# A change to a kernel

A Trainium2 kernel in raw Bass. Each change is traced through the code before it is run; then its result is given, and at the end why.

## The inputs

From the reference program:

~~~python
D_MODEL = 1024
BATCH = 1
SEQ = 256
DEPTH = 2
CHUNK = 64
HEAD_DIM = 64
ATT_HEADS = 8
ATT_KV_HEADS = 2
ATT_GROUP = ATT_HEADS // ATT_KV_HEADS
WINDOW = 128
WIN_CHUNKS = WINDOW // CHUNK
RET_HEADS = 4
RET_QK_DIM = 64
RET_V_DIM = 128
D_ATT = ATT_HEADS * HEAD_DIM
D_KV = ATT_KV_HEADS * HEAD_DIM
D_RQK = RET_HEADS * RET_QK_DIM
D_RET = RET_HEADS * RET_V_DIM
D_MIX = D_ATT + D_RET
D_IN = D_ATT + 2 * D_KV + 2 * D_RQK + 2 * D_RET
SPLIT_POINTS = [D_ATT, D_ATT + D_KV, D_ATT + 2 * D_KV, D_ATT + 2 * D_KV + D_RQK,
                D_ATT + 2 * D_KV + 2 * D_RQK, D_ATT + 2 * D_KV + 2 * D_RQK + D_RET]
N_BUCKETS = 32
MAX_DISTANCE = 128
D_FF = 2816
N_EXPERTS = 8
TOP_K = 2
N_DENSE = (DEPTH + 1) // 2
N_MOE = DEPTH // 2
EPS = 1e-6
NEG = -1e30
kernel_name = "hybrid_swa_sink_retention_moe_block"
f32 = jnp.float32
_drawn_inputs = setup_inputs
def setup_inputs(seed: int = 0) -> dict:
    key = jax.random.key(seed)
    ks = jax.random.split(key, 16)
    nrm = lambda k, shape, scale: jax.random.normal(k, shape, f32) * scale
    return {
        "x": nrm(ks[0], (BATCH, SEQ, D_MODEL), 1.0),
        "ln_mix": 1.0 + nrm(ks[1], (DEPTH, D_MODEL), 0.02),
        "w_in": nrm(ks[2], (DEPTH, D_MODEL, D_IN), D_MODEL ** -0.5),
        "w_out": nrm(ks[3], (DEPTH, D_MIX, D_MODEL), D_MIX ** -0.5),
        "rel_bias_table": nrm(ks[4], (N_BUCKETS, ATT_HEADS), 0.5),
        "sinks": nrm(ks[5], (DEPTH, ATT_HEADS), 1.0),
        "ln_ffn": 1.0 + nrm(ks[6], (DEPTH, D_MODEL), 0.02),
        "ffn_w_gate": nrm(ks[7], (N_DENSE, D_MODEL, D_FF), D_MODEL ** -0.5),
        "ffn_w_up": nrm(ks[8], (N_DENSE, D_MODEL, D_FF), D_MODEL ** -0.5),
        "ffn_w_down": nrm(ks[9], (N_DENSE, D_FF, D_MODEL), D_FF ** -0.5),
        "router_w": nrm(ks[10], (N_MOE, D_MODEL, N_EXPERTS), D_MODEL ** -0.5),
        "exp_w_gate": nrm(ks[11], (N_MOE, N_EXPERTS, D_MODEL, D_FF), D_MODEL ** -0.5),
        "exp_w_up": nrm(ks[12], (N_MOE, N_EXPERTS, D_MODEL, D_FF), D_MODEL ** -0.5),
        "exp_w_down": nrm(ks[13], (N_MOE, N_EXPERTS, D_FF, D_MODEL), D_FF ** -0.5),
        "ln_final": 1.0 + nrm(ks[14], (D_MODEL,), 0.02),
    }
def setup_inputs(seed=0):
    import zlib
    import numpy as np
    out = dict(_drawn_inputs(seed))
    spreads = {}
    factors = {'sinks': 3.158, 'ln_final': 2.878}
    for name, (base, spread) in spreads.items():
        noise = np.random.default_rng([zlib.crc32(name.encode()), seed]).standard_normal(out[name].shape)
        drawn = base * np.exp(spread * noise) if base else spread * noise
        out[name] = __import__('jax').numpy.asarray(drawn.astype(out[name].dtype))
    for name, factor in factors.items():
        out[name] = (out[name] * factor).astype(out[name].dtype)
    return out
~~~

## The kernel

This version passes the check below. Parts that the changes do not touch are left out, as marked.

~~~python
from contextlib import ExitStack
import numpy as np
import concourse.bass as bass
from concourse import mybir
F32 = mybir.dt.float32
F32R = mybir.dt.float32r
I32 = mybir.dt.int32
ALU = mybir.AluOpType
ACT = mybir.ActivationFunctionType
AX = mybir.AxisListType.X
P = 128
SEQ, D_MODEL, DEPTH = 256, 1024, 2
TT = SEQ // P
DK = D_MODEL // P
CHUNK, HEAD_DIM = 64, 64
NCH = SEQ // CHUNK
ATT_HEADS, KV_HEADS = 8, 2
PAIRS = ATT_HEADS // 2
RET_HEADS, RET_V = 4, 128
D_ATT = ATT_HEADS * HEAD_DIM
D_IN = 2304
COL_K, COL_V = 512, 640
COL_RQ, COL_RV, COL_RG = 768, 1280, 1792
N_BUCKETS, MAX_DISTANCE = 32, 128
D_FF = 2816
N_EXPERTS = 8
EPS = 1e-6
NEG = -1e30
REL = 192
UNIT = 2048
ALIGN = 512
PIECE = UNIT // 2
RING = 11
HIGHS, LOWS = 6, 3
IN_N = 256
IN_UNITS = D_IN // IN_N
OUT_UNITS = DK // 2
FC = 256
NJ = D_FF // FC
FT = D_FF // P
GU_UNITS = 2 * NJ
DOWN_UNITS = FT // 2
FFN_UNITS = GU_UNITS + DOWN_UNITS
FFN_PIECES = 2 * FFN_UNITS
GU_PIECES = 2 * GU_UNITS
MIX_UNITS = IN_UNITS + OUT_UNITS
MIX_PIECES = 2 * MIX_UNITS
FRONT_UNITS = 2 * MIX_UNITS + FFN_UNITS
FRONT_PIECES = 2 * FRONT_UNITS
IN_PIECES = 2 * IN_UNITS
PROB_TURN, RET_TURN, ATT_OUT, RET_OUT, YR_TURN = 12, 13, 14, 17, 20
RET_SCORE = {15: (0, 1), 16: (2, 3)}
SPREAD_BANKS = (4, 5, 2, 3)
C_ID, C_IOTA, C_TRI, C_ONE, C_DEC = 0, 128, 256, 384, 512
C_COS = C_DEC + RET_HEADS * 256
C_SIN = C_COS + TT * 64
C_RANK = C_SIN + TT * 64
C_FOLD = C_RANK + TT * N_EXPERTS
C_ALL = C_FOLD + N_EXPERTS
CHOSEN = 1000.0
def by_pool(p):
    return p % 4 == 3 and p < FRONT_PIECES - 2 * RING
def lows(p):
    return [sum(by_pool(q) == b for q in range(p + 1)) for b in (False, True)]
def constants():
# ... lines 66 to 68 left out
    c[:, C_IOTA:C_IOTA + P] = CHOSEN + n[None, :]
    c[:, C_TRI:C_TRI + P] = n[:, None] < n[None, :]
    c[:, C_ONE:C_ONE + P] = 1.0
    c[0:2 * N_EXPERTS, C_FOLD:C_FOLD + N_EXPERTS] = np.tile(np.eye(N_EXPERTS), (2, 1))
    diff = np.arange(256)[None, :] - n[:, None]
    for h in range(RET_HEADS):
        gamma = 1.0 - 2.0 ** (-5.0 - h)
# ... lines 76 to 79 left out
    sign = np.tile([-1.0, 1.0], 32)
# ... lines 81 to 86 left out
def bucket_rows():
    rel = np.arange(REL) - 127
    half = N_BUCKETS // 2
    exact = half // 2
    dist = np.abs(rel)
    ratio = np.log(np.maximum(dist, 1).astype(np.float32) / np.float32(exact)).astype(np.float32)
    large = exact + (ratio / np.float32(np.log(MAX_DISTANCE / exact)) * np.float32(half - exact)).astype(np.int32)
    bucket = np.where(rel > 0, half, 0) + np.where(dist < exact, dist, np.minimum(large, half - 1))
    return (np.arange(N_BUCKETS)[:, None] == bucket[None, :]).astype(np.float32)
class Chain:
    def __init__(self, eng, sem):
        self.eng, self.sem, self.n = eng, sem, 0
    def __call__(self, ins):
        self.n += 1
        ins.then_inc(self.sem, 1)
        self.eng.wait_ge(self.sem, self.n)
    def also(self, ins):
        self.n += 1
        ins.then_inc(self.sem, 1)
def trunk(nc, x, ln_mix, w_in, w_out, rel_bias_table, sinks, ln_ffn, ffn_w_gate, ffn_w_up, ffn_w_down,
          router_w, exp_w_gate, exp_w_up, exp_w_down, ln_final, consts, buckets, out):
    with ExitStack() as ctx:
        def sb(name, shape, dt=F32):
            return ctx.enter_context(nc.sbuf_tensor(name, shape, dt))
        def sem(name):
            return ctx.enter_context(nc.semaphore(name))
        gain_col = sb("gain_col", [P, 4 * DK])
        cst = sb("cst", [P, C_ALL])
# ... lines 115 to 129 left out
        posx = sb("posx", [P, TT, 17])
        gatex = sb("gatex", [P, TT, 17])
        rstd_e = sb("rstd_e", [P, 1])
        table_first = sb("table_first", [P, 1])
        passes_i = sb("passes_i", [P, 1], I32)
        rw_sb = sb("rw_sb", [P, DK, N_EXPERTS])
        rw_parts = sb("rw_parts", [P, DK, 2 * N_EXPERTS], F32R)
        gap = (ALIGN - (nc.sbuf_base + 31) // 32 * 32 % ALIGN) % ALIGN
        if gap:
            sb("gap", [P, gap // 4])
# ... lines 140 to 143 left out
        aT_hi = sb("aT_hi", [P, DK, SEQ], F32R)
        aT_lo = sb("aT_lo", [P, DK, SEQ], F32R)
        arena = sb("arena", [P, 48640 // 4])
        base_of = nc.sbuf_base - 48640
        def at(name, offset, shape, dt=F32):
            return nc.alloc_sbuf_tensor_at(name, shape, dt, offset=base_of + offset)
        y = at("y", 0, [P, TT, D_MODEL])
        xg_hi = at("xg_hi", 0, [P, TT, D_MODEL], F32R)
        xg = at("xg", 18432, [P, TT, D_MODEL])
# ... lines 153 to 170 left out
        hdT_hi = at("hdT_hi", 0, [P, FT, SEQ], F32R)
        hdT_lo = at("hdT_lo", 22528, [P, FT, SEQ], F32R)
        hid_d = at("hid_d", 45056, [P, TT, FC])
        lgT = at("lgT", 16384, [2 * N_EXPERTS, SEQ])
        mask3 = at("mask3", 26688, [P, 3 * N_EXPERTS])
        gain = at("gain", 43008, [P, D_MODEL])
        rt = [at(f"rt{n}", 17408 + 64 * n, [P, TT, N_EXPERTS]) for n in range(5)]
        rc = [at(f"rc{n}", 17728 + 32 * n, [P, TT]) for n in range(9)]
        passes_f = at("passes_f", 18048, [P, 1])
        heT_hi = at("heT_hi", 8192, [P, FT, P], F32R)
        heT_lo = at("heT_lo", 19456, [P, FT, P], F32R)
        hid_e = at("hid_e", 30720, [P, 2, FC])
        pick = at("pick", 32768, [P, TT, P], F32R)
        put = at("put", 33792, [P, TT * P], F32R)
        oe_hi = at("oe_hi", 34816, [P, D_MODEL], F32R)
        oe_lo = at("oe_lo", 38912, [P, D_MODEL], F32R)
        psum = ctx.enter_context(nc.psum_tensor("psum", [P, 8, 512], F32))
        def bank(b):
            return psum[:, b, :]
        def turned(n, k):
            b = ((0, 1, 4, 5) if n == 2 else (0, 1, 2, 3))[k // 2]
            return psum[:, b, (k % 2) * SEQ:(k % 2 + 1) * SEQ]
        def gain_of(n, k):
            col = ((n % 2) * DEPTH + n // 2) * DK + k
            return gain_col[:, col:col + 1]
        def proj_bank(layer, u, t):
            return 4 + (2 * u + t + 2 * layer) % 4
        def xg_lo(t, k):
            return (aT_hi, aT_lo)[t][:, k, P:2 * P]
# ... lines 200 to 203 left out
        skew = nc.dram_tensor("skew", [ATT_HEADS, 64, REL], F32, kind="Internal").ap()
# ... lines 205 to 212 left out
        gain_landed, rw_landed = sem("gain_landed"), sem("rw_landed")
        sinks_landed, product_out = sem("sinks_landed"), sem("product_out")
        skew_written, bias_landed = sem("skew_written"), sem("bias_landed")
        rows_ready, rows_done, rows_out = sem("rows_ready"), sem("rows_done"), sem("rows_out")
        xg_made, xg_hi_made, xg_lo_made, router_done, lgT_out = (
            sem("xg_made"), sem("xg_hi_made"), sem("xg_lo_made"), sem("router_done"), sem("lgT_out"))
        squared, var_made, root_made = sem("squared"), sem("var_made"), sem("root_made")
        rstd_made = sem("rstd_made")
        h_turned, h_hi, h_lo = sem("h_turned"), sem("h_hi"), sem("h_lo")
# ... lines 222 to 231 left out
        x_added = sem("x_added")
        gate_made, hid_made = sem("gate_made"), sem("hid_made")
        hid_turned, hidT_hi, hidT_lo = sem("hid_turned"), sem("hidT_hi"), sem("hidT_lo")
        rw_split, logits_done, mask_made, e2_made = sem("rw_split"), sem("logits_done"), sem("mask_made"), sem("e2_made")
        gap_made, ranked, route_ready = sem("gap_made"), sem("ranked"), sem("route_ready")
        e_gate, e_hid = sem("e_gate"), sem("e_hid")
        e_turned, e_hi, e_lo = sem("e_turned"), sem("e_hi"), sem("e_lo")
        picked, gathered, g_hi, g_lo = sem("picked"), sem("gathered"), sem("g_hi"), sem("g_lo")
        pick_turned, put_ready = sem("pick_turned"), sem("put_ready")
        put_cleared = sem("put_cleared")
        oe_hi_made, oe_lo_made, spread = sem("oe_hi_made"), sem("oe_lo_made"), sem("spread")
        banks_cleared, rstd_gathered, rstd_e_made = sem("banks_cleared"), sem("rstd_gathered"), sem("rstd_e_made")
# ... lines 244 to 246 left out
        for layer in range(DEPTH):
# ... lines 248 to 252 left out
        def landed_by(kind):
            return 32 if kind == "gu" else 16
# ... lines 255 to 264 left out
        def wait_lows(eng, p):
            b = by_pool(p)
            eng.wait_ge((lo_vec, lo_pool)[b], lows(p)[b])
        assert FFN_UNITS % RING == 0
        assert FFN_PIECES % HIGHS == 0 and FFN_PIECES % LOWS == 0
        def high_slot(p):
            return w_hi[:, (p - FRONT_PIECES) % HIGHS, :]
        def low_slot(p):
            return w_lo[:, (p - FRONT_PIECES) % LOWS, :]
        def raw_piece(slot, half):
            return raw[:, slot, half * PIECE:(half + 1) * PIECE]
        def high_part(act, p):
            if p >= FRONT_PIECES:
                return
            if p == 0:
                act.wait_ge(first_landed, 16)
            elif p % 2 == 0 or p == 1:
                act.wait_ge(raw_landed[(p // 2) % RING], front_landed[p // 2])
            if p >= HIGHS:
                act.wait_ge(piece_used, p - HIGHS + 1)
            nc.scalar.activation(high_slot(p), raw_piece((p // 2) % RING, p % 2), ACT.Copy).then_inc(hi_made, 1)
        def low_part(eng, p, pool):
            if p >= FRONT_PIECES or by_pool(p) != pool:
                return
            eng.wait_ge(hi_made, p + 1)
            if p >= LOWS:
                eng.wait_ge(piece_used, p - LOWS + 1)
            eng.tensor_tensor(low_slot(p), raw_piece((p // 2) % RING, p % 2),
                              high_slot(p).bitcast(F32), ALU.subtract).then_inc((lo_vec, lo_pool)[pool], 1)
        def high_part_e(act, i, q):
            if q >= FFN_PIECES:
                return
            slot = e_slot[q // 2]
            if q % 2 == 0:
                act.wait_ge(raw_landed[slot], e_total[slot] * i + (front_total[slot] + e_landed[q // 2]))
            act.wait_ge(piece_used, FFN_PIECES * i + (FRONT_PIECES + q - HIGHS + 1))
            nc.scalar.activation(w_hi[:, q % HIGHS, :], raw_piece(slot, q % 2), ACT.Copy).then_inc(hi_made, 1)
        def low_part_e(eng, i, q):
            if q >= FFN_PIECES:
                return
            eng.wait_ge(hi_made, FFN_PIECES * i + (FRONT_PIECES + q + 1))
            eng.wait_ge(piece_used, FFN_PIECES * i + (FRONT_PIECES + q - LOWS + 1))
            eng.tensor_tensor(w_lo[:, q % LOWS, :], raw_piece(e_slot[q // 2], q % 2),
                              w_hi[:, q % HIGHS, :].bitcast(F32), ALU.subtract).then_inc(lo_vec, 1)
# ... lines 309 to 311 left out
            def load(kind, slot, u, gate, up, down):
                if kind == "gu":
                    j, half = u // 2, u % 2
                    dst = raw[:, slot, :].rearrange("p (k g n) -> p k g n", k=4, g=2)
                    for g, w in enumerate((gate, up)):
                        src = w[half * 4 * P:(half + 1) * 4 * P, j * FC:(j + 1) * FC]
                        sp.dma_start(dst[:, :, g, :], src.rearrange("(k p) n -> p k n", p=P)).then_inc(raw_landed[slot], 16)
                else:
                    dst = raw[:, slot, :].rearrange("p (k n) -> p k n", k=2)
                    src = down[u * 2 * P:(u + 1) * 2 * P, :]
                    sp.dma_start(dst, src.rearrange("(k p) n -> p k n", p=P)).then_inc(raw_landed[slot], 16)
            def load_x(h):
                cols = slice(512 * h, 512 * (h + 1))
                sp.dma_start(x_sb[:, :, cols], x[0, :, cols].rearrange("(t p) d -> p t d", p=P)).then_inc(x_landed[h], 16)
# ... lines 326 to 391 left out
        def _(pool):
# ... lines 393 to 417 left out
            for layer in range(DEPTH):
                for s in range(MIX_PIECES):
                    if layer == 0 and s == 3:
                        pool.dma_start(rw_sb[:], router_w[0].rearrange("(k p) e -> p k e", p=P)).then_inc(rw_landed, 16)
                    if s == 5:
                        pool.wait_ge(skew_written, 16)
# ... lines 424 to 439 left out
            pool.wait_ge(x_added, 12)
            for t in range(TT):
                pool.tensor_tensor(xg[:, t, :], x_sb[:, t, :], gain[:], ALU.mult).then_inc(xg_made, 1)
            pool.wait_ge(router_done, 1)
            for t in range(TT):
                pool.wait_ge(xg_hi_made, t + 1)
                pool.tensor_tensor((aT_hi, aT_lo)[t][:, :, P:2 * P], xg[:, t, :].rearrange("p (k d) -> p k d", d=P),
                                   xg_hi[:, t, :].bitcast(F32).rearrange("p (k d) -> p k d", d=P), ALU.subtract).then_inc(xg_lo_made, 1)
            pool.wait_ge(xg_made, TT)
            pool.dma_start(gain[:], ln_final.partition_broadcast(P)).then_inc(gain_landed, 16)
            pool.wait_ge(route_ready, 1)
            n = pool.value_load(passes_i[0:1, 0:1], min_val=1, max_val=2)
            pool.wait_ge(gain_landed, 32)
            pool.wait_ge(x_added, n * (4 * N_EXPERTS) + 14)
            pool.tensor_tensor(xg[:, 0, :], x_sb[:, 0, :], gain[:], ALU.mult).then_inc(xg_made, 1)
        @block.scalar
        def _(act):
            high = lambda p: high_part(act, p)
            act.dma_start(cst[:, 0:P], consts[:, 0:P]).then_inc(i_landed, 16)
            act.dma_start(gain_rows[2 * DK:4 * DK, :], ln_ffn.rearrange("l (k d) -> (l k) d", d=P)).then_inc(g_landed, 16)
            act.dma_start(bucket_sb[:], buckets).then_inc(t_landed, 16)
            def norm_squares(n):
                if n == 0:
                    for h in range(2):
                        act.wait_ge(x_landed[h], 16)
                elif n < 4:
                    act.wait_ge(x_added, 4 * n)
                for t in range(TT):
                    nc.scalar.activation(squares[:, t, :], x_sb[:, t, :], ACT.Square,
                                         accum_out=ssum[:, t:t + 1]).then_inc(squared, 1)
            def norm_root(n):
                act.wait_ge(var_made, n + 1)
                nc.scalar.activation(rstd[:, 1, :], rstd[:, 0, :], ACT.Sqrt).then_inc(root_made, 1)
            def turned_high(n, tiles=range(DK)):
                for k in tiles:
                    if k % 2 == 0:
                        act.wait_ge(h_turned, 4 * n + k // 2 + 1)
                    nc.scalar.activation(aT_hi[:, k, :], turned(n, k), ACT.Copy, scale=gain_of(n, k)).then_inc(h_hi, 1)
# ... lines 478 to 481 left out
            for layer in range(DEPTH):
# ... lines 483 to 499 left out
                for s in range(MIX_PIECES):
# ... lines 501 to 511 left out
                    if s == 6:
                        act.wait_ge(qk_turned, layer + 1)
                        nc.scalar.activation(q_att[:, :, 0:P], bank(0).rearrange("p (k t) -> p k t", k=4), ACT.Copy).then_inc(qk_ready, 1)
                        nc.scalar.activation(k_att[:], bank(2).rearrange("p (k t) -> p k t", k=2), ACT.Copy).then_inc(qk_ready, 1)
                    if s == 8:
                        act.wait_ge(max_ready, layer + 1)
# ... lines 518 to 523 left out
                    if s == PROB_TURN:
                        for c in (0, 1):
                            act.wait_ge(prob_turned, NCH * layer + c + 1)
                            nc.scalar.activation(probT[:, c, :], bank(c), ACT.Copy).then_inc(probT_act, 1)
                    if s == RET_TURN:
                        act.wait_ge(r_turned, 2 * layer + 1)
                        nc.scalar.activation(qk_ret[:, :, 0:P], bank(2).rearrange("p (k t) -> p k t", k=4), ACT.Copy).then_inc(r_ready, 1)
                    if s == 17:
                        act.wait_ge(piece_used, first + IN_PIECES)
                        act.wait_ge(att_done, layer + 1)
                        for t in range(TT):
                            nc.scalar.activation(aT_hi[:, 0:4, t * P:(t + 1) * P], bank(t).rearrange("p (k t) -> p k t", k=4),
                                                 ACT.Copy).then_inc(ya_hi, 1)
                    if layer == 0 and s == 21:
                        act.wait_ge(rw_landed, 16)
                        nc.scalar.activation(rw_parts[:, :, 0:N_EXPERTS], rw_sb[:], ACT.Copy).then_inc(rw_split, 1)
                    if s == 9:
                        high(first + 8 + HIGHS)
                    if s not in (8, MIX_PIECES - 1):
# ... lines 543 to 555 left out
                    if s == YR_TURN:
                        act.wait_ge(yr_turned, layer + 1)
                        for t in range(TT):
                            nc.scalar.activation(aT_hi[:, 4:8, t * P:(t + 1) * P], bank(t).rearrange("p (k t) -> p k t", k=4),
                                                 ACT.Copy).then_inc(yr_hi, 1)
                first += MIX_PIECES
                n = 2 * layer + 1
                turned_high(n, range(4))
                high(first - 1 + HIGHS)
                turned_high(n, range(4, DK))
                if layer == 1:
                    break
                norm_squares(n)
                norm_root(n)
                def dense_high(j):
                    act.wait_ge(hid_turned, j + 1)
                    nc.scalar.activation(hdT_hi[:, 2 * j:2 * j + 2, :], bank(4 + j % 2).rearrange("p (k t) -> p k t", k=2),
                                         ACT.Copy).then_inc(hidT_hi, 1)
                for s in range(FFN_PIECES):
                    j = s // 4
                    if s < GU_PIECES and s % 4 == 3:
                        act.wait_ge(rstd_made, n + 1)
                        for t in range(TT):
# ... lines 579 to 581 left out
                            nc.scalar.activation(hid_d[:, t, :], psum[:, (2 * j + t) % 4, 0:FC], ACT.Silu,
                                                 scale=rstd[:, 2, t:t + 1]).then_inc(gate_made, 1)
                    if s % 4 == 1 and 1 <= j <= NJ:
                        dense_high(j - 1)
                    if s < FFN_PIECES - 1:
                        high(first + s + HIGHS)
                first += FFN_PIECES
            norm_squares(3)
            norm_root(3)
            for t in range(TT):
                act.wait_ge(xg_made, t + 1)
                nc.scalar.activation(xg_hi[:, t, :], xg[:, t, :], ACT.Copy).then_inc(xg_hi_made, 1)
            act.wait_ge(gap_made, 1)
            nc.scalar.activation(rc[4][:], rc[3][:], ACT.Exp).then_inc(e2_made, 1)
            act.wait_ge(route_ready, 1)
            n_pass = act.value_load(passes_i[0:1, 0:1], min_val=1, max_val=2)
            def gather_high(i):
                for b in range(2):
                    act.wait_ge(gathered, 2 * i + (b + 1))
                    nc.scalar.activation(aT_hi[:, 4 * b:4 * b + 4, 0:P], bank(2 + b).rearrange("p (k t) -> p k t", k=4),
                                         ACT.Copy).then_inc(g_hi, 1)
            def output_high(i):
                act.wait_ge(piece_used, FFN_PIECES * i + FRONT_PIECES)
                for b in range(2):
                    nc.scalar.activation(oe_hi[:, 512 * b:512 * (b + 1)], bank(6 + b), ACT.Copy).then_inc(oe_hi_made, 1)
            with act.Fori(0, n_pass * N_EXPERTS) as i:
                nc.scalar.activation(table_first[:], ssum[:, 0:1], ACT.Silu)
# ... lines 609 to 643 left out
        def _(dve):
            link = Chain(dve, vec_links)
            low = lambda p: low_part(dve, p, False)
            def factor(var, root, scratch, fac):
                link(dve.reciprocal(fac, root))
                link(dve.tensor_tensor(scratch, fac, fac, ALU.mult))
                link(dve.tensor_tensor(scratch, scratch, var, ALU.mult))
                link(dve.tensor_scalar(scratch, scratch, -0.5, 1.5, ALU.mult, ALU.add))
                return dve.tensor_tensor(fac, fac, scratch, ALU.mult)
            def norm_var(n):
                dve.wait_ge(squared, TT * (n + 1))
                dve.tensor_scalar(rstd[:, 0, :], ssum[:], 1.0 / D_MODEL, EPS, ALU.mult, ALU.add).then_inc(var_made, 1)
            def norm_factor(n):
                dve.wait_ge(root_made, n + 1)
                factor(rstd[:, 0, :], rstd[:, 1, :], newton[:, 0, 0:2], rstd[:, 2, :]).then_inc(rstd_made, 1)
                dve.wait_ge(rstd_made, n + 1)
            def turned_low(n, tiles=range(DK)):
                for k in tiles:
                    dve.wait_ge(h_hi, DK * n + (k | 1) + 1)
                    dve.scalar_tensor_tensor(out=aT_lo[:, k, :], in0=turned(n, k), scalar=gain_of(n, k), in1=aT_hi[:, k, :].bitcast(F32),
                                             op0=ALU.mult, op1=ALU.subtract).then_inc(h_lo, 1)
            def add_to_x(n, banks, last):
                for half in range(2):
                    for t in range(TT):
                        if 2 * half + t < 3:
                            dve.wait_ge(product_out, 3 * n + 2 * half + t + 1)
                        else:
                            dve.wait_ge(piece_used, last + 1)
                        xs = x_sb[:, t, 512 * half:512 * (half + 1)]
                        dve.tensor_tensor(xs, bank(banks[2 * t + half]), xs, ALU.add).then_inc(x_added, 1)
# ... lines 674 to 677 left out
            for layer in range(DEPTH):
# ... lines 679 to 694 left out
                for s in range(MIX_PIECES):
                    if s < IN_PIECES and s % 2 == 1:
# ... lines 697 to 699 left out
                        if u == COL_K // IN_N:
                            keys = psum[:, proj_bank(layer, u, 1), 0:128].rearrange("p (h d) -> p h d", h=KV_HEADS)
                            for twice in range(2):
                                dve.tensor_scalar(k_twice[:, 1, :, twice, :], keys, rstd[:, 2, 1:2], None, ALU.mult).then_inc(k_doubled, 1)
                        dve.tensor_scalar(proj[:, 1, u * IN_N:(u + 1) * IN_N], psum[:, proj_bank(layer, u, 1), 0:IN_N],
                                          rstd[:, 2, 1:2], None, ALU.mult).then_inc(proj_vec, 1)
                    if layer == 0 and s == 21:
                        dve.wait_ge(rw_split, 1)
                        dve.tensor_tensor(rw_parts[:, :, N_EXPERTS:], rw_sb[:], rw_parts[:, :, 0:N_EXPERTS].bitcast(F32),
                                          ALU.subtract).then_inc(rw_split, 1)
                    if s == 6:
                        dve.wait_ge(qk_turned, layer + 1)
                        dve.tensor_copy(q_att[:, :, P:2 * P], bank(1).rearrange("p (k t) -> p k t", k=4)).then_inc(qk_ready, 1)
# ... lines 713 to 716 left out
                    if s == 7:
# ... lines 718 to 729 left out
                        link(dve.tensor_tensor(esink[:].rearrange("p (c k) -> p c k", c=NCH), sink, smax3, ALU.subtract))
                        dve.tensor_scalar(nmax[:], smax[:], -1.0, None, ALU.mult).then_inc(max_ready, 1)
                    if s == 10:
                        dve.wait_ge(exp_done, 17 * (layer + 1))
# ... lines 734 to 761 left out
                    if s == 17:
                        for t in range(TT):
                            dve.wait_ge(r_squared, TT * layer + t + 1)
                            link(dve.tensor_reduce(rsum[:, 4 * t:4 * t + 4], o_sq[:, t, :].rearrange("p (h e) -> p h e", e=RET_V), AX, ALU.add))
                        dve.tensor_scalar(rvar[:], rsum[:], 1.0 / RET_V, EPS, ALU.mult, ALU.add).then_inc(rvar_made, 1)
                        dve.wait_ge(swished, TT * (layer + 1))
                        for t in range(TT):
# ... lines 769 to 777 left out
                    if s == YR_TURN:
                        for t in range(TT):
                            dve.wait_ge(yr_hi, TT * layer + t + 1)
                            yr = slice(t * P, (t + 1) * P)
                            dve.tensor_tensor(aT_lo[:, 4:8, yr], bank(t).rearrange("p (k t) -> p k t", k=4),
                                              aT_hi[:, 4:8, yr].bitcast(F32), ALU.subtract).then_inc(yr_lo, 1)
                first += MIX_PIECES
                add_to_x(2 * layer, (4, 5, 6, 7), first - 1)
                turned_low(2 * layer + 1, range(4))
                low(first - 1 + LOWS)
                turned_low(2 * layer + 1, range(4, DK))
                if layer == 1:
                    break
                n = 1
                norm_var(n)
                norm_factor(n)
                for s in range(FFN_PIECES):
# ... lines 795 to 800 left out
                    if s % 4 == 1 and 1 <= j <= NJ:
                        dve.wait_ge(hidT_hi, j)
                        cols = slice(2 * (j - 1), 2 * j)
                        dve.tensor_tensor(hdT_lo[:, cols, :], bank(4 + (j - 1) % 2).rearrange("p (k t) -> p k t", k=2),
                                          hdT_hi[:, cols, :].bitcast(F32), ALU.subtract).then_inc(hidT_lo, 1)
                    if s < FFN_PIECES - 1:
                        low(first + s + LOWS)
                first += FFN_PIECES
                add_to_x(1, (6, 7, 2, 3), first - 1)
            link.also(dve.memset(mask3[:, 2 * N_EXPERTS:], 0.0))
            link.also(dve.memset(posx[:, :, 16:17], -1.0))
            link(dve.memset(gatex[:, :, 0:1], 0.0))
            dve.wait_ge(router_done, 1)
            dve.tensor_copy(lgT[:], psum[0:2 * N_EXPERTS, 6, 0:SEQ]).then_inc(lgT_out, 1)
            norm_var(3)
            dve.wait_ge(logits_done, 1)
            lg = psum[:, 4, 0:TT * N_EXPERTS].rearrange("p (t e) -> p t e", t=TT)
            order = cst[:, C_RANK:C_RANK + TT * N_EXPERTS].rearrange("p (t e) -> p t e", t=TT)
# ... lines 819 to 821 left out
            def wide(c):
                return c.unsqueeze(2).to_broadcast([P, TT, N_EXPERTS])
            def first_largest(values, top, hot):
                link(dve.tensor_reduce(top, values, AX, ALU.max))
                for t in range(TT):
                    step = link if t == TT - 1 else link.also
                    step(dve.scalar_tensor_tensor(out=tmp[:, t, :], in0=values[:, t, :], scalar=top[:, t:t + 1], in1=order[:, t, :],
                                                  op0=ALU.is_equal, op1=ALU.mult))
                link(dve.tensor_reduce(col, tmp, AX, ALU.max))
                link(dve.tensor_tensor(hot, tmp, wide(col), ALU.is_equal))
            first_largest(lg, top1, hot1)
            link(dve.scalar_tensor_tensor(out=rest, in0=hot1, scalar=-3e38, in1=lg, op0=ALU.mult, op1=ALU.add))
            first_largest(rest, top2, hot2)
            dve.tensor_tensor(mask, hot1, hot2, ALU.add).then_inc(mask_made, 1)
            link.also(dve.tensor_tensor(diff, top2, top1, ALU.subtract))
            norm_factor(3)
# ... lines 838 to 843 left out
            def mark_slots(i):
                for t in range(TT):
                    slot = posx[:, t, i:i + 1] if isinstance(i, int) else posx[:, t, bass.ds(i, 1)]
                    dve.tensor_scalar(pick[:, t, :], iota, slot, None, ALU.is_equal).then_inc(picked, 1)
            def gather_low(i, b):
                dve.wait_ge(g_hi, 2 * i + (b + 1))
                dve.tensor_tensor(aT_lo[:, 4 * b:4 * b + 4, 0:P], bank(2 + b).rearrange("p (k t) -> p k t", k=4),
                                  aT_hi[:, 4 * b:4 * b + 4, 0:P].bitcast(F32), ALU.subtract).then_inc(g_lo, 1)
            def rstd_low(i):
                dve.wait_ge(rstd_gathered, i + 1)
                dve.tensor_copy(rstd_e[:], psum[:, 5, 300:301]).then_inc(rstd_e_made, 1)
            def output_low(i):
                for b in range(2):
                    dve.wait_ge(oe_hi_made, 2 * i + (b + 1))
                    cols = slice(512 * b, 512 * (b + 1))
                    dve.tensor_tensor(oe_lo[:, cols], bank(6 + b), oe_hi[:, cols].bitcast(F32), ALU.subtract).then_inc(oe_lo_made, 1)
            def add_output(i):
                dve.wait_ge(x_added, 4 * i + 12)
                for t in range(TT):
                    for half in range(2):
                        dve.wait_ge(spread, 4 * i + (2 * t + half + 1))
                        xs = x_sb[:, t, 512 * half:512 * (half + 1)]
                        dve.scalar_tensor_tensor(out=xs, in0=bank(SPREAD_BANKS[2 * t + half]), scalar=gatex[:, t, bass.ds(i, 1)], in1=xs,
                                                 op0=ALU.mult, op1=ALU.add).then_inc(x_added, 1)
            mark_slots(0)
            link.also(dve.tensor_scalar(posx[:, :, 8:16], posx[:, :, 0:8], -float(P), None, ALU.add))
            link(dve.tensor_scalar(passes_f[:], passes_f[:], float(P), 1.0, ALU.is_gt, ALU.add))
            dve.tensor_copy(passes_i[:], passes_f[:]).then_inc(route_ready, 1)
            dve.wait_ge(e2_made, 1)
            link(dve.tensor_scalar(total, e2, 1.0, None, ALU.add))
            link(dve.reciprocal(part1, total))
            link(dve.tensor_tensor(part2, e2, part1, ALU.mult))
            link.also(dve.tensor_tensor(gates, hot1, wide(part1), ALU.mult))
            link(dve.tensor_tensor(tmp, hot2, wide(part2), ALU.mult))
            for r in range(2):
                link.also(dve.tensor_tensor(gatex[:, :, 8 * r + 1:8 * r + 9], gates, tmp, ALU.add))
            for b in range(2):
                dve.memset(oe_hi[:, 512 * b:512 * (b + 1)].bitcast(F32), 0.0).then_inc(put_cleared, 1)
            dve.memset(put[:].bitcast(F32), 0.0).then_inc(put_cleared, 1)
            dve.wait_ge(route_ready, 1)
            n_pass = dve.value_load(passes_i[0:1, 0:1], min_val=1, max_val=2)
            with dve.Fori(0, n_pass * N_EXPERTS) as i:
# ... lines 886 to 927 left out
        def _(pe):
            def turn(dst, src):
                return pe.matmul(dst, src, ident, is_transpose=True, start=True, stop=True, skip_group_check=True)
            def mm(dst, a, b, start, stop):
                return pe.matmul(dst, a, b, start=start, stop=stop, skip_group_check=True)
# ... lines 933 to 1133 left out
                                ins = turn(psum[:, 4 + (j - 1) % 2, col:col + P], hid_d[:, t, k * P:(k + 1) * P])
                        ins.then_inc(hid_turned, 1)
                first += FFN_PIECES
            pe.wait_ge(rw_split, 2)
            router = psum[0:2 * N_EXPERTS, 6, 0:SEQ]
            for k in range(DK):
                pe.wait_ge(h_hi, 3 * DK + k + 1)
                mm(router, rw_parts[:, k, :], aT_hi[:, k, :], k == 0, False)
                pe.wait_ge(h_lo, 3 * DK + k + 1)
                ins = mm(router, rw_parts[:, k, :], aT_lo[:, k, :], False, k == DK - 1)
            ins.then_inc(router_done, 1)
            pe.wait_ge(lgT_out, 1)
            pe.wait_ge(c_landed, 16)
            for t in range(TT):
                ins = mm(psum[:, 4, t * N_EXPERTS:(t + 1) * N_EXPERTS], lgT[:, t * P:(t + 1) * P],
                         cst[0:2 * N_EXPERTS, C_FOLD:C_FOLD + N_EXPERTS], True, True)
            ins.then_inc(logits_done, 1)
            pe.wait_ge(mask_made, 1)
            mm(psum[:, 5, 0:24], tri, mask3[:], True, False)
            mm(psum[:, 5, 8:24], ones, mask3[:, 0:16], False, False)
            mm(psum[:, 5, 16:24], ones, mask3[:, 0:8], False, True).then_inc(ranked, 1)
            def gather(count):
                pe.wait_ge(picked, count)
                for part in range(2):
                    for k in range(DK):
                        dst = psum[:, 2 + k // 4, (k % 4) * P:(k % 4 + 1) * P]
                        for t in range(TT):
                            tokens = xg_lo(t, k) if part else xg_hi[:, t, k * P:(k + 1) * P]
                            first_one, last_one = part == t == k % 4 == 0, part == t == 1 and k % 4 == 3
                            ins = mm(dst, tokens, pick[:, t, :], first_one, last_one)
                            if last_one:
                                ins.then_inc(gathered, 1)
                    if part == 0:
                        pe.wait_ge(xg_lo_made, TT)
                for t in range(TT):
                    ins = mm(psum[:, 5, 300:301], pick[:, t, :].bitcast(F32), rstd[:, 2, t:t + 1], t == 0, t == TT - 1)
                ins.then_inc(rstd_gathered, 1)
            def spread_out(i, final=False):
                if not final:
                    pe.wait_ge(rstd_e_made, i + 1)
                for t in range(TT):
                    for half in range(2):
                        if t == 0:
                            pe.wait_ge(oe_hi_made, 2 * i + (half + 1))
                            pe.wait_ge(oe_lo_made, 2 * i + (half + 1))
                        cols = slice(512 * half, 512 * (half + 1))
                        b = SPREAD_BANKS[2 * t + half]
                        mm(bank(b), put[:, t * P:(t + 1) * P], oe_hi[:, cols], True, False)
                        mm(bank(b), put[:, t * P:(t + 1) * P], oe_lo[:, cols], False, True).then_inc(spread, 1)
            pe.wait_ge(rstd_made, 4)
            pe.wait_ge(xg_hi_made, TT)
            gather(2)
            pe.wait_ge(put_cleared, 3)
            for b in range(2):
                ins = mm(bank(6 + b), put[:, 0:P], oe_hi[:, 512 * b:512 * (b + 1)], True, True)
            ins.then_inc(banks_cleared, 1)
            pe.wait_ge(route_ready, 1)
            n_pass = pe.value_load(passes_i[0:1, 0:1], min_val=1, max_val=2)
            with pe.Fori(0, n_pass * N_EXPERTS) as i:
# ... lines 1193 to 1238 left out
_INS = ["x", "ln_mix", "w_in", "w_out", "rel_bias_table", "sinks", "ln_ffn", "ffn_w_gate", "ffn_w_up", "ffn_w_down",
        "router_w", "exp_w_gate", "exp_w_up", "exp_w_down", "ln_final"]
def kernel(**inputs):
    import concourse.bacc as bacc
    from concourse.bass_utils import run_bass_kernel_spmd
    nc = bacc.Bacc("TRN2", target_bir_lowering=False, num_devices=1)
    arrays = {f"in_{name}": np.ascontiguousarray(inputs[name]) for name in _INS}
    arrays["const_tables"] = constants()
    arrays["const_buckets"] = bucket_rows()
    args = [nc.dram_tensor(name, a.shape, mybir.dt.from_np(a.dtype), kind="ExternalInput").ap() for name, a in arrays.items()]
    out = nc.dram_tensor("out", (1, SEQ, D_MODEL), F32, kind="ExternalOutput").ap()
    trunk(nc, *args, out)
    r = run_bass_kernel_spmd(nc, [arrays], core_ids=[0])
    return r.results[0]["out"]
~~~

## The check

Each version is built for the chip and then run in the instruction-level simulator with its race detector on. The run must end, and the outputs must be finite and agree with the reference within bounds. A version can fail by a data race, a semaphore race, a deadlock, NaN or inf, wrong values, a read of memory that it has not written, or a refusal by the build. The simulator fills memory that was never written with NaN and refuses most reads of bytes that still belong to an earlier tile. The race detector takes semaphore waits and drains, with what follows from them, as order. Queue order serves between TensorE's matmuls and transposes, except in the row-tile case below; on another engine it does not order a compute instruction's write after an earlier compute instruction's read, whatever the distance. It also counts as data races, when nothing orders them, two engines on one PSUM bank and 32-partition quadrant, reads included; two matmuls from different row tiles of one tiling mode into one bank and quadrant; and two Pool instructions in which different Q7 cores both read or both write the same 16 partitions, the cores being counted from each operand's start partition. A wait on an engine's compute instruction covers its earlier compute instructions. Most reads of SBUF or PSUM bytes last written under another tensor's name are refused, padding included.

## Change 1, to the kernel above

~~~diff
--- before.py
+++ after.py
@@ -55,8 +55,7 @@
 C_COS = C_DEC + RET_HEADS * 256
 C_SIN = C_COS + TT * 64
 C_RANK = C_SIN + TT * 64
-C_FOLD = C_RANK + TT * N_EXPERTS
-C_ALL = C_FOLD + N_EXPERTS
+C_ALL = C_RANK + TT * N_EXPERTS
 CHOSEN = 1000.0
 def by_pool(p):
     return p % 4 == 3 and p < FRONT_PIECES - 2 * RING
@@ -69,7 +68,6 @@
     c[:, C_IOTA:C_IOTA + P] = CHOSEN + n[None, :]
     c[:, C_TRI:C_TRI + P] = n[:, None] < n[None, :]
     c[:, C_ONE:C_ONE + P] = 1.0
-    c[0:2 * N_EXPERTS, C_FOLD:C_FOLD + N_EXPERTS] = np.tile(np.eye(N_EXPERTS), (2, 1))
     diff = np.arange(256)[None, :] - n[:, None]
     for h in range(RET_HEADS):
         gamma = 1.0 - 2.0 ** (-5.0 - h)
@@ -133,7 +131,6 @@
         table_first = sb("table_first", [P, 1])
         passes_i = sb("passes_i", [P, 1], I32)
         rw_sb = sb("rw_sb", [P, DK, N_EXPERTS])
-        rw_parts = sb("rw_parts", [P, DK, 2 * N_EXPERTS], F32R)
         gap = (ALIGN - (nc.sbuf_base + 31) // 32 * 32 % ALIGN) % ALIGN
         if gap:
             sb("gap", [P, gap // 4])
@@ -171,8 +168,8 @@
         hdT_hi = at("hdT_hi", 0, [P, FT, SEQ], F32R)
         hdT_lo = at("hdT_lo", 22528, [P, FT, SEQ], F32R)
         hid_d = at("hid_d", 45056, [P, TT, FC])
-        lgT = at("lgT", 16384, [2 * N_EXPERTS, SEQ])
-        mask3 = at("mask3", 26688, [P, 3 * N_EXPERTS])
+        rT = at("rT", 26624, [P, DK, SEQ])
+        mask3 = at("mask3", 18112, [P, 3 * N_EXPERTS])
         gain = at("gain", 43008, [P, D_MODEL])
         rt = [at(f"rt{n}", 17408 + 64 * n, [P, TT, N_EXPERTS]) for n in range(5)]
         rc = [at(f"rc{n}", 17728 + 32 * n, [P, TT]) for n in range(9)]
@@ -214,8 +211,8 @@
         sinks_landed, product_out = sem("sinks_landed"), sem("product_out")
         skew_written, bias_landed = sem("skew_written"), sem("bias_landed")
         rows_ready, rows_done, rows_out = sem("rows_ready"), sem("rows_done"), sem("rows_out")
-        xg_made, xg_hi_made, xg_lo_made, router_done, lgT_out = (
-            sem("xg_made"), sem("xg_hi_made"), sem("xg_lo_made"), sem("router_done"), sem("lgT_out"))
+        xg_made, xg_hi_made, xg_lo_made = sem("xg_made"), sem("xg_hi_made"), sem("xg_lo_made")
+        rT_act, rT_vec = sem("rT_act"), sem("rT_vec")
         squared, var_made, root_made = sem("squared"), sem("var_made"), sem("root_made")
         rstd_made = sem("rstd_made")
         h_turned, h_hi, h_lo = sem("h_turned"), sem("h_hi"), sem("h_lo")
@@ -232,7 +229,7 @@
         x_added = sem("x_added")
         gate_made, hid_made = sem("gate_made"), sem("hid_made")
         hid_turned, hidT_hi, hidT_lo = sem("hid_turned"), sem("hidT_hi"), sem("hidT_lo")
-        rw_split, logits_done, mask_made, e2_made = sem("rw_split"), sem("logits_done"), sem("mask_made"), sem("e2_made")
+        logits_done, mask_made, e2_made = sem("logits_done"), sem("mask_made"), sem("e2_made")
         gap_made, ranked, route_ready = sem("gap_made"), sem("ranked"), sem("route_ready")
         e_gate, e_hid = sem("e_gate"), sem("e_hid")
         e_turned, e_hi, e_lo = sem("e_turned"), sem("e_hi"), sem("e_lo")
@@ -440,11 +437,6 @@
             pool.wait_ge(x_added, 12)
             for t in range(TT):
                 pool.tensor_tensor(xg[:, t, :], x_sb[:, t, :], gain[:], ALU.mult).then_inc(xg_made, 1)
-            pool.wait_ge(router_done, 1)
-            for t in range(TT):
-                pool.wait_ge(xg_hi_made, t + 1)
-                pool.tensor_tensor((aT_hi, aT_lo)[t][:, :, P:2 * P], xg[:, t, :].rearrange("p (k d) -> p k d", d=P),
-                                   xg_hi[:, t, :].bitcast(F32).rearrange("p (k d) -> p k d", d=P), ALU.subtract).then_inc(xg_lo_made, 1)
             pool.wait_ge(xg_made, TT)
             pool.dma_start(gain[:], ln_final.partition_broadcast(P)).then_inc(gain_landed, 16)
             pool.wait_ge(route_ready, 1)
@@ -534,9 +526,6 @@
                         for t in range(TT):
                             nc.scalar.activation(aT_hi[:, 0:4, t * P:(t + 1) * P], bank(t).rearrange("p (k t) -> p k t", k=4),
                                                  ACT.Copy).then_inc(ya_hi, 1)
-                    if layer == 0 and s == 21:
-                        act.wait_ge(rw_landed, 16)
-                        nc.scalar.activation(rw_parts[:, :, 0:N_EXPERTS], rw_sb[:], ACT.Copy).then_inc(rw_split, 1)
                     if s == 9:
                         high(first + 8 + HIGHS)
                     if s not in (8, MIX_PIECES - 1):
@@ -559,12 +548,12 @@
                             nc.scalar.activation(aT_hi[:, 4:8, t * P:(t + 1) * P], bank(t).rearrange("p (k t) -> p k t", k=4),
                                                  ACT.Copy).then_inc(yr_hi, 1)
                 first += MIX_PIECES
+                if layer == 1:
+                    break
                 n = 2 * layer + 1
                 turned_high(n, range(4))
                 high(first - 1 + HIGHS)
                 turned_high(n, range(4, DK))
-                if layer == 1:
-                    break
                 norm_squares(n)
                 norm_root(n)
                 def dense_high(j):
@@ -586,6 +575,9 @@
                     if s < FFN_PIECES - 1:
                         high(first + s + HIGHS)
                 first += FFN_PIECES
+            for k in (0, 1, 4, 5):
+                act.wait_ge(h_turned, 12 + k // 2 + 1)
+                nc.scalar.activation(rT[:, k, :], turned(3, k), ACT.Copy, scale=gain_of(3, k)).then_inc(rT_act, 1)
             norm_squares(3)
             norm_root(3)
             for t in range(TT):
@@ -703,10 +695,6 @@
                                 dve.tensor_scalar(k_twice[:, 1, :, twice, :], keys, rstd[:, 2, 1:2], None, ALU.mult).then_inc(k_doubled, 1)
                         dve.tensor_scalar(proj[:, 1, u * IN_N:(u + 1) * IN_N], psum[:, proj_bank(layer, u, 1), 0:IN_N],
                                           rstd[:, 2, 1:2], None, ALU.mult).then_inc(proj_vec, 1)
-                    if layer == 0 and s == 21:
-                        dve.wait_ge(rw_split, 1)
-                        dve.tensor_tensor(rw_parts[:, :, N_EXPERTS:], rw_sb[:], rw_parts[:, :, 0:N_EXPERTS].bitcast(F32),
-                                          ALU.subtract).then_inc(rw_split, 1)
                     if s == 6:
                         dve.wait_ge(qk_turned, layer + 1)
                         dve.tensor_copy(q_att[:, :, P:2 * P], bank(1).rearrange("p (k t) -> p k t", k=4)).then_inc(qk_ready, 1)
@@ -782,12 +770,16 @@
                             dve.tensor_tensor(aT_lo[:, 4:8, yr], bank(t).rearrange("p (k t) -> p k t", k=4),
                                               aT_hi[:, 4:8, yr].bitcast(F32), ALU.subtract).then_inc(yr_lo, 1)
                 first += MIX_PIECES
+                if layer == 1:
+                    for b in range(2):
+                        dve.memset(oe_hi[:, 512 * b:512 * (b + 1)].bitcast(F32), 0.0).then_inc(put_cleared, 1)
+                    dve.memset(put[:].bitcast(F32), 0.0).then_inc(put_cleared, 1)
                 add_to_x(2 * layer, (4, 5, 6, 7), first - 1)
+                if layer == 1:
+                    break
                 turned_low(2 * layer + 1, range(4))
                 low(first - 1 + LOWS)
                 turned_low(2 * layer + 1, range(4, DK))
-                if layer == 1:
-                    break
                 n = 1
                 norm_var(n)
                 norm_factor(n)
@@ -807,11 +799,12 @@
                         low(first + s + LOWS)
                 first += FFN_PIECES
                 add_to_x(1, (6, 7, 2, 3), first - 1)
+            for k in (2, 3, 6, 7):
+                dve.wait_ge(h_turned, 12 + k // 2 + 1)
+                dve.tensor_scalar(rT[:, k, :], turned(3, k), gain_of(3, k), None, ALU.mult).then_inc(rT_vec, 1)
             link.also(dve.memset(mask3[:, 2 * N_EXPERTS:], 0.0))
             link.also(dve.memset(posx[:, :, 16:17], -1.0))
             link(dve.memset(gatex[:, :, 0:1], 0.0))
-            dve.wait_ge(router_done, 1)
-            dve.tensor_copy(lgT[:], psum[0:2 * N_EXPERTS, 6, 0:SEQ]).then_inc(lgT_out, 1)
             norm_var(3)
             dve.wait_ge(logits_done, 1)
             lg = psum[:, 4, 0:TT * N_EXPERTS].rearrange("p (t e) -> p t e", t=TT)
@@ -866,9 +859,13 @@
                         dve.scalar_tensor_tensor(out=xs, in0=bank(SPREAD_BANKS[2 * t + half]), scalar=gatex[:, t, bass.ds(i, 1)], in1=xs,
                                                  op0=ALU.mult, op1=ALU.add).then_inc(x_added, 1)
             mark_slots(0)
-            link.also(dve.tensor_scalar(posx[:, :, 8:16], posx[:, :, 0:8], -float(P), None, ALU.add))
             link(dve.tensor_scalar(passes_f[:], passes_f[:], float(P), 1.0, ALU.is_gt, ALU.add))
             dve.tensor_copy(passes_i[:], passes_f[:]).then_inc(route_ready, 1)
+            for t in range(TT):
+                dve.wait_ge(xg_hi_made, t + 1)
+                dve.tensor_tensor((aT_hi, aT_lo)[t][:, :, P:2 * P], xg[:, t, :].rearrange("p (k d) -> p k d", d=P),
+                                  xg_hi[:, t, :].bitcast(F32).rearrange("p (k d) -> p k d", d=P), ALU.subtract).then_inc(xg_lo_made, 1)
+            link.also(dve.tensor_scalar(posx[:, :, 8:16], posx[:, :, 0:8], -float(P), None, ALU.add))
             dve.wait_ge(e2_made, 1)
             link(dve.tensor_scalar(total, e2, 1.0, None, ALU.add))
             link(dve.reciprocal(part1, total))
@@ -877,9 +874,6 @@
             link(dve.tensor_tensor(tmp, hot2, wide(part2), ALU.mult))
             for r in range(2):
                 link.also(dve.tensor_tensor(gatex[:, :, 8 * r + 1:8 * r + 9], gates, tmp, ALU.add))
-            for b in range(2):
-                dve.memset(oe_hi[:, 512 * b:512 * (b + 1)].bitcast(F32), 0.0).then_inc(put_cleared, 1)
-            dve.memset(put[:].bitcast(F32), 0.0).then_inc(put_cleared, 1)
             dve.wait_ge(route_ready, 1)
             n_pass = dve.value_load(passes_i[0:1, 0:1], min_val=1, max_val=2)
             with dve.Fori(0, n_pass * N_EXPERTS) as i:
@@ -1134,20 +1128,18 @@
                                 ins = turn(psum[:, 4 + (j - 1) % 2, col:col + P], hid_d[:, t, k * P:(k + 1) * P])
                         ins.then_inc(hid_turned, 1)
                 first += FFN_PIECES
-            pe.wait_ge(rw_split, 2)
-            router = psum[0:2 * N_EXPERTS, 6, 0:SEQ]
+            pe.wait_ge(rw_landed, 16)
             for k in range(DK):
-                pe.wait_ge(h_hi, 3 * DK + k + 1)
-                mm(router, rw_parts[:, k, :], aT_hi[:, k, :], k == 0, False)
-                pe.wait_ge(h_lo, 3 * DK + k + 1)
-                ins = mm(router, rw_parts[:, k, :], aT_lo[:, k, :], False, k == DK - 1)
-            ins.then_inc(router_done, 1)
-            pe.wait_ge(lgT_out, 1)
+                pe.wait_ge((rT_act, rT_vec)[k // 2 % 2], 2 * (k // 4) + k % 2 + 1)
+                for t in range(TT):
+                    ins = mm(psum[:, 4, t * N_EXPERTS:(t + 1) * N_EXPERTS], rT[:, k, t * P:(t + 1) * P], rw_sb[:, k, :],
+                             k == 0 and t == 0, k == DK - 1 and t == TT - 1)
+            ins.then_inc(logits_done, 1)
+            pe.wait_ge(put_cleared, 3)
+            for b in range(2):
+                ins = mm(bank(6 + b), put[:, 0:P], oe_hi[:, 512 * b:512 * (b + 1)], True, True)
+            ins.then_inc(banks_cleared, 1)
             pe.wait_ge(c_landed, 16)
-            for t in range(TT):
-                ins = mm(psum[:, 4, t * N_EXPERTS:(t + 1) * N_EXPERTS], lgT[:, t * P:(t + 1) * P],
-                         cst[0:2 * N_EXPERTS, C_FOLD:C_FOLD + N_EXPERTS], True, True)
-            ins.then_inc(logits_done, 1)
             pe.wait_ge(mask_made, 1)
             mm(psum[:, 5, 0:24], tri, mask3[:], True, False)
             mm(psum[:, 5, 8:24], ones, mask3[:, 0:16], False, False)
@@ -1183,10 +1175,6 @@
             pe.wait_ge(rstd_made, 4)
             pe.wait_ge(xg_hi_made, TT)
             gather(2)
-            pe.wait_ge(put_cleared, 3)
-            for b in range(2):
-                ins = mm(bank(6 + b), put[:, 0:P], oe_hi[:, 512 * b:512 * (b + 1)], True, True)
-            ins.then_inc(banks_cleared, 1)
             pe.wait_ge(route_ready, 1)
             n_pass = pe.value_load(passes_i[0:1, 0:1], min_val=1, max_val=2)
             with pe.Fori(0, n_pass * N_EXPERTS) as i:
~~~

### Trace

1. Hunks in order.
- Constants: `C_FOLD` goes and `C_ALL` shrinks by 8 columns.
- `rw_parts` and `lgT` go. `rT` [P, 8, 256] fp32 is new at arena offset 26624. `mask3` moves from 26688 to 18112.
- Semaphores `router_done`, `lgT_out` and `rw_split` go. `rT_act` and `rT_vec` are new.
- Pool: the `router_done` wait and the `xg_lo` subtractions go.
- Act: the `rw_parts` copy goes. The layer 1 break moves above `turned_high(3)` and `high(first - 1 + HIGHS)`. Four `rT` copies are added for k = 0, 1, 4, 5.
- DVE: the `rw_parts` subtraction goes. The memsets of `oe_hi` and `put` move before `add_to_x(2)`. The break moves above `turned_low(3)`. Four `rT` writes are added for k = 2, 3, 6, 7. The `lgT` copy goes. The `xg_lo` subtractions arrive after `route_ready`, and the `posx[:, :, 8:16]` op moves after them.
- PE: the router is now `rT` × `rw_sb` into bank 4. The clearing matmuls into banks 6 and 7 move from after `gather(2)` to just after it.

2. Arena bytes per partition.
- `rT`: 8·256·4 = 8192 bytes, 26624 to 34816.
- `put`: 256·4 = 1024 bytes, 33792 to 34816.
- `pick`: 32768 to 33792. `hid_e`: 30720 to 32768.
- `oe_hi`: 34816 to 38912.
- `xg`: 18432 to 26624. `mask3`: 96 bytes, 18112 to 18208, above `passes_f` (18048 to 18052) and below `xg`.

Each k of `rT` takes 1024 bytes, so `rT[:, k, :]` starts at 26624 + 1024k. k = 4 and 5 cover `hid_e`. k = 6 starts at 32768, which is `pick`. k = 7 starts at 33792 and ends at 34816, which is exactly `put`.

3. Dropped blocks at layer 1. IN_UNITS = 9, MIX_UNITS = 13, MIX_PIECES = 26, FFN_UNITS = 33, FFN_PIECES = 66, FRONT_PIECES = 2·(26 + 33) = 118. After layer 1's mixer, first = 26 + 66 + 26 = 118. `high(123)` and `low(120)` return at `p >= FRONT_PIECES`, so they did nothing before. `h_hi` and `h_lo` now stop at 24. The printed waits for 25 to 32 were in the removed router loop and in `turned_low(3)`, so no printed wait starves. `turn_h` and the PE mixer body are left out.

4. The early memsets on DVE. They write `oe_hi` (34816 to 38912) and `put`, and raise `put_cleared` to 3. No wait stands directly before them. The mixer's arena tensors are declared in the left-out lines 153 to 170, so an overlap with bytes still in use cannot be formed from the printed code. The last printed DVE waits before them are on `yr_hi` at s = 20. This stays open and carries no weight in the verdict beyond a possibility.

5. `add_to_x(2, (4, 5, 6, 7), 117)` reads banks 4, 6, 5, 7 and raises `x_added` from 8 to 12. The transposes for n = 3 read `x_sb` after these adds. Their wait is in `turn_h`, unchanged by the diff.

6. `rT` writers and banks. `turned(3, k)` uses bank k // 2 of (0, 1, 2, 3). Act reads bank 0 (k = 0, 1; `h_turned` ≥ 13) and bank 2 (k = 4, 5; ≥ 15). DVE reads bank 1 (k = 2, 3; ≥ 14) and bank 3 (k = 6, 7; ≥ 16). The two engines never share a bank. The counts match the old `4 * n + k // 2 + 1` at n = 3. A PSUM input with an SBUF pointer scalar is legal on VectorE.

7. Does `rT[:, 7, :]` race with the memset of `put`? Both are VectorE writes to 33792–34816. Between them DVE waits on `h_turned` ≥ 16. If the PE transposes wait on `x_added`, then that increment comes from a DVE instruction after the memsets, and a wait on an engine's compute instruction covers its earlier compute instructions. That chain orders the memset before the `rT` write, with one link in the left-out `turn_h`. The old `turned_low(3)` needed the same link for correct values. On any schedule, the last writer of those bytes is now the `tensor_scalar` into `rT`, not the memset of `put`.

8. Router matmuls. `(rT_act, rT_vec)[k // 2 % 2]` with count `2 * (k // 4) + k % 2 + 1` gives k = 0: act 1; k = 1: act 2; k = 2: vec 1; k = 3: vec 2; k = 4: act 3; k = 5: act 4; k = 6: vec 3; k = 7: vec 4. Each matches the writers' order. lhsT is [128, 128] fp32, rhs is [128, 8] fp32, and the output is [128 tokens, 8]. Only k = 0, t = 0 has start set. The Trainium skill, PSUM — Partial Sum Buffer, states that this first matmul clears the written-bits of the whole bank, so a later group on disjoint columns overwrites at first and then adds. Columns 0:8 and 8:16 are disjoint, so t = 1 sums correctly. Bank 4's last reader, `add_to_x(2)`, precedes DVE's `rT` writes, but k = 0 waits only on `rT_act`; its order comes through `h_turned` as in step 7. `rw_sb` is covered by `pe.wait_ge(rw_landed, 16)`.

9. The clearing matmuls. `pe.wait_ge(put_cleared, 3)` is long met. Next comes `mm(bank(6 + b), put[:, 0:P], oe_hi[...], True, True)`. `put[:, 0:P]` is bytes 33792 to 34304. Who wrote them last? PE has just passed `rT_vec` ≥ 4 for k = 7, so the DVE write of `rT[:, 7, :]` has completed. Nothing writes `put` between that write and this matmul: the memset now lies earlier in DVE's program, and the loop has not started. The read is ordered after the write, so it is no race. It is a read through the name `put` of bytes last written under the name `rT`, and the check refuses exactly that. The product would be zero because `oe_hi` is zero, but the refusal does not depend on the value. This happens on every schedule, at b = 0.

10. Remaining places.
- Banks 6 and 7 are rewritten after DVE's reads in `add_to_x(2)`; `rT_vec` ≥ 1 comes from a later DVE instruction and covers those reads.
- `mark_slots(0)` overwrites `rT[:, 6, :]` as `pick` after `dve.wait_ge(logits_done, 1)`, which orders it behind the router reads.
- The moved `xg_lo` writes into `aT_hi` and `aT_lo` wait on `xg_hi_made`, which follows `xg_made`. The router no longer reads `aT`. PE waits on `xg_lo_made` ≥ 2 after part 0 of `gather`, and DVE needs nothing from that gather to reach them, so no cycle forms.
- `gather(2)` writes banks 2 and 3 after PE's waits on `rT_act` 4 and `rT_vec` 4, which cover the reads of those banks.
- Pool's `gain` DMA keeps `pool.wait_ge(xg_made, TT)`.
- The `mask3` memset at its new offset is followed by `link`.

11. Weighing. The build has no visible ground to refuse. The early memsets of step 4 might meet mixer tensors, but their offsets are not printed, so a race there is only possible. The read of `put[:, 0:P]` in step 9 follows from printed offsets and printed waits and is certain on every schedule. The forecast is a refused read of bytes that still belong to `rT`, at the first clearing matmul into bank 6.

Verdict before the run: it reads memory that it has not written, or goes out of bounds (chance of passing: 5 in 100).

### Result

The version read memory that it had not written, or went out of bounds.

~~~text
RuntimeError: Attempt to read data for sbuf tensor put_95 (id: 83) accessed memory that's potentially conflicting with
  - rT_73 (line 146, 
~~~

## Trying a fix

Step 9 found this fault: `put_95` is the stationary operand `put[:, 0:P]` of the clearing matmul, and `rT_73` wrote those bytes last; the message is cut after line 146. This repair zeroes `put` after the router reads `rT`, since iteration 0 likely uses it too.

~~~diff
--- before.py
+++ after.py
@@ -774,5 +774,4 @@
                     for b in range(2):
                         dve.memset(oe_hi[:, 512 * b:512 * (b + 1)].bitcast(F32), 0.0).then_inc(put_cleared, 1)
-                    dve.memset(put[:].bitcast(F32), 0.0).then_inc(put_cleared, 1)
                 add_to_x(2 * layer, (4, 5, 6, 7), first - 1)
                 if layer == 1:
@@ -808,4 +807,5 @@
             norm_var(3)
             dve.wait_ge(logits_done, 1)
+            dve.memset(put[:].bitcast(F32), 0.0).then_inc(put_cleared, 1)
             lg = psum[:, 4, 0:TT * N_EXPERTS].rearrange("p (t e) -> p t e", t=TT)
             order = cst[:, C_RANK:C_RANK + TT * N_EXPERTS].rearrange("p (t e) -> p t e", t=TT)
~~~

The wait on `logits_done` orders the memset after every router read of `rT`, and `put_cleared` still totals 3. PE raises `logits_done` before it waits for that 3, and DVE needs nothing from the clearing matmuls before the memset, so no cycle forms. `put` stays zero until the loop. The remaining risk is the still early memset of `oe_hi` over mixer tensors whose offsets are not printed, and the left-out transposes. Chance of passing: 84 in 100.

The patched version passed the check.

The run confirms that the refused read is gone and that the early memset of `oe_hi` passes, though the patched version was not run on a chip. The patch cures the fault, since the memset of `put` is again the last write of those bytes when PE reads them. It gives up the early memset of `put`, and the clearing matmuls now also wait for a memset behind `logits_done`. Placing `put` outside `rT` would mend it too. That iteration 0 uses `put` rests on left-out lines.

## Why change 1 failed

The rule comes from the check: most reads of bytes last written under another tensor's name are refused, whatever the order of the two accesses. Before the change there was no `rT`, and the memset of `put` stood late in the DVE program, after the gates. No other printed write touched those bytes between that memset and the clearing matmuls.

On a chip (not run), this matmul is ordered and multiplies finite values by a zeroed `oe_hi`, so it gives zero. Whether a later read in the left-out expert loop needs `put` itself to be zero is not printed, so harm is unsettled.

The trace in hindsight. The forecast was right. Step 9 decided it, resting on the offsets of step 2 and the last-writer finding of step 7. Steps 4, 5, 7 and 8 leaned on left-out lines: the mixer's arena tensors and the wait in `turn_h`. The patched version keeps the early `oe_hi` memset and the waits around bank 4, so in the simulator those doubts are closed for `oe_hi` and for bank 4. It moves the memset of `put` behind `logits_done`, so it tests neither that memset at its early place nor the memset-to-`rT` order of step 7.

To carry over. When a change adds a tensor at a fixed arena offset, or moves a write or a read of a tensor that shares bytes with another, work out the byte range of each slice and find the last writer, by name, before each read of the overlapped tensor.
